# A change to a kernel

A Trainium2 kernel in raw Bass. Each change is traced through the code before it is run; then its result is given, and at the end why.

## The inputs

From the reference program:

~~~python
D_MODEL = 1024
BATCH = 1
SEQ = 256
DEPTH = 2
MEM_LEN = 256
EPS = 1e-6
N_EVEN = (DEPTH + 1) // 2
N_ODD = DEPTH // 2
MLSTM_HEADS = 4
MLSTM_DQK = 64
MLSTM_DV = 128
MLSTM_CHUNK = 64
GATE_SOFTCAP = 15.0
SB_HEADS = 4
SB_DH = 128
SB_BLOCK = 128
GDN_HEADS = 8
GDN_DK = 128
GDN_DV = 128
GDN_CONV = 4
GDN_CHUNK = 64
XA_HEADS = 4
XA_DH = D_MODEL // XA_HEADS
D_FF = 4 * D_MODEL
ML_QK = MLSTM_HEADS * MLSTM_DQK
ML_V = MLSTM_HEADS * MLSTM_DV
SB_W = SB_HEADS * SB_DH
AB_SIZES = (ML_QK, ML_QK, ML_V, ML_V, MLSTM_HEADS, MLSTM_HEADS, SB_W, SB_W, SB_W)
AB_IN = sum(AB_SIZES)
AB_OUT = ML_V + SB_W
GDN_QK = GDN_HEADS * GDN_DK
GDN_VW = GDN_HEADS * GDN_DV
GDN_CONV_CH = 2 * GDN_QK + GDN_VW
C_SIZES = (GDN_CONV_CH, GDN_VW, GDN_HEADS, GDN_HEADS)
C_IN = sum(C_SIZES)
HEAD_DIM = 64
ROPE_DIM = HEAD_DIM // 4
ROPE_THETA = 500000.0
N_FOX_HEADS = 8
N_DSA_HEADS = 8
N_MOBA_HEADS = D_MODEL // HEAD_DIM
DSA_KV_RANK = 128
DSA_NOPE_DIM = HEAD_DIM - ROPE_DIM
DSA_V_DIM = HEAD_DIM
def setup_inputs(seed=0):
    out = dict(first_inputs(seed))
    for name, value in second_inputs(seed + 1).items():
        if name != "x":
            out[name + "_2"] = value
    return out
def setup_inputs(seed=0):
    import zlib
    import numpy as np
    out = dict(_drawn_inputs(seed))
    spreads = {}
    factors = {'ab_b_i': 8.0,
     'ab_head_gain': 5.139,
     'c_head_gain': 6.787,
     'xa_norm': 8.0,
     'mem_norm': 8.0,
     'attn_norm_2': 5.035,
     'ffn_norm_2': 4.976,
     'final_norm_2': 2.839,
     'g_ckv_2': 8.0,
     'conv_b_2': 8.0}
    for name, (base, spread) in spreads.items():
        noise = np.random.default_rng([zlib.crc32(name.encode()), seed]).standard_normal(out[name].shape)
        drawn = base * np.exp(spread * noise) if base else spread * noise
        out[name] = jnp.asarray(drawn.astype(out[name].dtype))
    for name, factor in factors.items():
        out[name] = (out[name] * factor).astype(out[name].dtype)
    return out
~~~

## The kernel

This version passes the check below. Parts that the changes do not touch are left out, as marked.

~~~python
from contextlib import ExitStack
import numpy as np
import concourse.bass as bass
from concourse import mybir
F32 = mybir.dt.float32
F32R = mybir.dt.float32r
I32 = mybir.dt.int32
ACT = mybir.ActivationFunctionType
ALU = mybir.AluOpType
AX = mybir.AxisListType.X
P = 128
T = 256
TT = T // P
D = 1024
C = D // P
# ... lines 16 to 22 left out
BANKS = 4
ML_H, SB_H, GD_H, XA_H, FOX_H, DSA_H, IDX_H, MOBA_H = 4, 4, 8, 4, 8, 8, 4, 16
FF = 4096
FF2 = 2816
FF2_C = FF2 // P
TOPK = 64
LEVELS = 7
def stream_plan():
    plan = []
    def add(name, k, m):
        plan.append((name, k * m // (P * P * PANEL)))
    add("ab_in", D, 3 * D); add("xk0", D, D); add("xv0", D, D); add("ab_out", D, D)
    for l in range(2):
# ... lines 36 to 39 left out
        add(f"w1_{l}", D, FF); add(f"w2_{l}", FF, D)
# ... lines 41 to 62 left out
def _small_columns():
    at = 0
    for name, n in (("mix_norm", 2 * C), ("ab_b_i", 1), ("ab_b_f", 1), ("w_if", C * 8), ("xa_norm", 2 * C), ("mem_norm", C), ("mlp_norm", 2 * C), ("final_norm", C),
                    ("attn_norm_2", 2 * C), ("ffn_norm_2", 2 * C), ("final_norm_2", C), ("ab_head_gain", ML_H),
                    ("c_head_gain", 1), ("c_conv_w", 24 * 4), ("conv_w_2", 2 * FF2_C * 3), ("conv_b_2", 2 * FF2_C),
# ... lines 68 to 73 left out
class Counts:
    def __init__(self, eng, sems):
        self.eng, self.sems, self.seen = eng, sems, {}
    def expect(self, name, n=1):
        self.seen[name] = self.seen.get(name, 0) + n
        return self.seen[name]
    def more(self, name, n=1):
        self.eng.wait_ge(self.sems(name), self.expect(name, n))
def build_program(nc, panels, consts_in, smalls_in, x_in, mem_in, pos_in, out):
    with ExitStack() as ctx:
        def sb(name, shape, dt=F32):
            return ctx.enter_context(nc.sbuf_tensor(name, shape, dt))
        sems = {}
        def sem(name):
            if name not in sems:
                sems[name] = ctx.enter_context(nc.semaphore(name))
            return sems[name]
# ... lines 91 to 99 left out
        xT = sb("xT", [P, C, T])
        spare_hi, x_hi = sb_over("spare_hi", "x_hi", [P, C, T], F32, F32R)
        spare_lo, x_lo = sb_over("spare_lo", "x_lo", [P, C, T], F32, F32R)
        memn, mem_hi = sb_over("memn", "mem_hi", [P, C, T], F32, F32R)
        mem_lo = sb("mem_lo", [P, C, T], F32R)
        sq = sb("sq", [P, C, T])
        scratch, mix_hi = sb_over("scratch", "mix_hi", [P, C, T], F32, F32R)
        mixT, mix_lo = sb_over("mixT", "mix_lo", [P, C, T], F32, F32R)
# ... lines 108 to 115 left out
        ps_act = ctx.enter_context(nc.psum_tensor("ps_act", [P, BANKS, 2 * T], F32))
        ps_dve = ctx.enter_context(nc.psum_tensor("ps_dve", [P, BANKS, 2 * T], F32))
# ... lines 118 to 140 left out
        def pair(ap):
            return ap.rearrange("p (a b) -> p a b", b=T)
        def spread_rows(ap):
            return ap.rearrange("p (a b) -> p a b", a=1).broadcast_to((ap.shape[0], 2, ap.shape[1]))
        def plain(ap):
            return ap.bitcast(F32)
# ... lines 147 to 177 left out
        gd_head_parts, gd_gate_parts = mix_hi[:, 4:6, :], mix_lo[:, 2:4, :]
        qk_sq = [area(8192 + 512 * i, 2, T) for i in range(GD_H)]
        conv_y = [sq[:, 2 * i:2 * i + 2, :] for i in range(4)]
# ... lines 181 to 197 left out
        rope_tmp = sq[:, 2:4, :]
# ... lines 199 to 208 left out
        h_hi, h_lo = area(0, 32, T, of=work_r), area(8192, 32, T, of=work_r)
        f_hi, f_lo = area(0, FF2_C, T, of=work_r), area(5632, FF2_C, T, of=work_r)
# ... lines 211 to 217 left out
        def _(sp):
# ... lines 219 to 221 left out
            sp.dma_start(xT[:, :, :], x_in).then_inc(sem("stream_here"), 16)
# ... lines 223 to 239 left out
            for c in range(0, C, 2):
                sp.wait_ge(sem("renewed"), C + c + 2)
                sp.dma_start(out[:, c:c + 2, :], xT[:, c:c + 2, :]).then_inc(sem("stored"), 16)
            sp.wait_ge(sem("stored"), 16 * C // 2)
        @block.gpsimd
        def _(pool):
            def low_part(s, n):
                pool.wait_ge(sem("hi_made"), n + 1)
                for half in range(2):
                    cs = slice(half * PANEL * P // 2, (half + 1) * PANEL * P // 2)
                    pool.tensor_tensor(ring_lo[:, s, cs], ring[:, s, cs], plain(ring_hi[:, s, cs]),
                                       ALU.subtract).then_inc(sem("lo_made"), 1)
            rounds = N_PANELS // RING
            with pool.Fori(0, rounds) as r:
                for s in range(RING):
                    low_part(s, r * RING + s)
# ... lines 256 to 275 stand in the diff
                ins = pe.matmul(o, lhsT, rhs, start=start, stop=stop, skip_group_check=True)
                mark(ins, full)
            def mark(ins, full):
                if full:
                    ins.then_inc(sem(f"{full}_full"), 1)
                elif state["used"]:
                    ins.then_inc(sem("panels_used"), 1)
                    state["used"] -= 1
            def flip(o, a, full=None):
                mark(pe.transpose(o, a, ident[0:a.shape[0], 0:a.shape[0]]), full)
            def low_ready(n, b):
                if b % (PANEL // 2) == 0:
# ... lines 288 to 295 stand in the diff
                    cols = slice(b * P, (b + 1) * P)
                    mm(half, ring_hi[:, s, cols], src[0][:, b, :], b == 0, False)
# ... lines 298 to 303 stand in the diff
                    o = bank(who, freed_by)
                    for m in range(m0, m0 + 2):
                        half, k = o[:, (m - m0) * T:(m - m0 + 1) * T], 0
                        while k < k_chunks:
                            n, b0 = divmod(state["block"], PANEL)
                            s, blocks = n % RING, min(PANEL - b0, k_chunks - k)
                            state["block"] += blocks
                            if m in skip:
                                pe.wait_ge(sem("lo_made"), 2 * n + 2)
                                state["used"] += 1
                                k += blocks
                                continue
                            arriving = need and m == 0
                            if b0 == 0 and not arriving:
                                pe.wait_ge(sem("hi_made"), n + 1)
                            for i in range(2):
                                for b in range(b0, b0 + blocks):
                                    kk, cols = k + b - b0, slice(b * P, (b + 1) * P)
                                    last = kk == k_chunks - 1
                                    if i == 0:
                                        if arriving and b == PANEL - 2 and between is not None:
                                            state["block"] -= blocks
                                            third = third_tile_ahead(who, src, between)
                                            state["block"] += blocks
                                        if arriving:
                                            need(kk)
                                            low_ready(n, b)
                                        if m != 2 or between is None or b >= PANEL - 2:
                                            mm(half, ring_hi[:, s, cols], src[0][:, kk, :], kk == 0, False)
                                            mm(half, ring_hi[:, s, cols], src[1][:, kk, :], False, False)
                                    if i == 1 and not arriving:
                                        low_ready(n, b)
                                    if i == (0 if arriving else 1):
                                        state["used"] += b == PANEL - 1
                                        full = last and (m == m0 + 1 or m + 1 in skip)
                                        mm(half, ring_lo[:, s, cols], src[0][:, kk, :], False, last,
                                           who if full else None)
                            k += blocks
                    if then and m0 == 0:
                        then()
                    if after:
                        after(m0 // 2)
            def project_tokens(who, freed_by, src, n_banks):
                for p in range(n_banks):
                    o = bank(who, freed_by)
# ... lines 349 to 353 left out
                    for t in range(TT):
# ... lines 355 to 359 left out
                        if t == 0:
                            pe.wait_ge(sem("lo_made"), 2 * (n + 2))
                        for k in range(C):
                            end = t == TT - 1 and k == C - 1
                            state["used"] += 2 if end else 0
# ... lines 365 to 370 stand in the diff
                    at = n * (2 * (32 // n) * (k // (32 // n)) + k % (32 // n))
                    mm(o[0:32 + n, 0:T], w[:, at:at + 32 + n], xT[:, k, :], k == 0, k == C - 1,
                       "dve" if k == C - 1 else None)
            def norm_sums(added=0):
                o = bank("act", "norm_used")
                chunks = ([0, 1] if added else []) + list(range(2 * added, C))
                for k in chunks:
                    if k == 0 and added:
                        told.more("squares_added")
                    elif k % 2 == 0:
                        told.more("squared")
                    mm(o[:, 0:T], ones, sq[:, k, :], k == 0, k == chunks[-1], "act" if k == chunks[-1] else None)
            def pairs_of(name):
                def need(k):
                    if k % 2 == 0:
                        told.more(name)
                return need
            x_parts, mix_parts = (x_hi, x_lo), (mix_hi, mix_lo)
            def softmax_heads(heads, scores, values):
                at = {}
                for s in range(heads + 3):
                    if s < heads:
                        scores(s, bank("dve", "smax"))
                    if 2 <= s < heads + 2:
                        h = s - 2
                        o = bank("act", "act_out")
                        at[h] = told.seen["act_out"]
# ... lines 398 to 402 left out
                    if s >= 3:
                        h = s - 3
                        pe.wait_ge(sem("act_out"), at[h])
                        o = bank("act", "mix_out")
                        parts = values(h)
                        p = probs_t[h % 2]
                        for n, (to, v) in enumerate(parts):
                            last = "act" if n == len(parts) - 1 else None
# ... lines 411 to 417 stand in the diff
                for s in range(pairs + 4):
                    if s < pairs:
                        o = [bank("dve", "smax") for _ in range(2)]
                        if bias:
                            for i in range(2):
# ... lines 423 to 429 left out
                    if 2 <= s < pairs + 2:
# ... lines 431 to 436 left out
                        at[s - 2] = told.seen["act_out"]
# ... lines 438 to 448 left out
                    if s >= 4:
                        p = s - 4
                        pe.wait_ge(sem("head_scaled"), told.seen["head_scaled"] - min(1, pairs + 3 - s))
                        head_cols[name, p] = state["act"] % BANKS
                        o = bank("act", "mix_lo")
                        for t in range(TT):
# ... lines 455 to 461 stand in the diff
            def memory_values(banks):
                project_tokens("act", "mem_values", mem_parts, banks)
            def xa():
                project("dve", "xa_q", x_parts, C, 8, need=pairs_of("stream_parts"), between=0,
                        then=lambda: norm_sums(added=4))
                pe.wait_ge(sem("xa_q"), told.seen["xa_q"])
# ... lines 468 to 474 left out
                            for c in range(2)]
                softmax_heads(XA_H, scores, values)
                out_project()
            def mlp(l):
                hidden_from[f"w1_{l}"] = state["dve"] % BANKS
# ... lines 480 to 493 stand in the diff
                mm(bank("dve", "roped"), rot, raw, True, True, "dve")
            def norm_and_gates_ab():
                pe.wait_ge(sem("ones_here"), 16)
                norm_sums()
                narrow("w_if", ML_H)
            project("dve", "ab_scaled", x_parts, C, 8, need=pairs_of("stream_parts"), then=norm_and_gates_ab)
# ... lines 500 to 532 left out
            def mlstm_products(s):
                if s in (2, 3):
                    project_tokens("act", "act_out", x_parts, 1)
                else:
                    project("dve", "ab_scaled", x_parts, C, 2)
            sb_at, sb_scaled_at = told.seen["act_out"], told.seen["ab_scaled"]
# ... lines 539 to 554 left out
            pe.wait_ge(sem("act_out"), told.seen["act_out"])
            pe.wait_ge(sem("ab_scaled"), told.seen["ab_scaled"] - 2)
# ... lines 557 to 569 left out
                if s == 0:
                    told.more("mem_parts", C // 2)
                if s < ML_H:
                    memory_keys(2)
            memory_values(1)
            for g in range(2):
# ... lines 576 to 582 stand in the diff
            def norm_and_gates_c():
                norm_sums(added=4)
                narrow("w_ba", GD_H)
            pick = const("pick").rearrange("p (h c) -> p h c", h=GD_H)
            def head_sums(i):
                if i == 9:
                    state["head_bank"] = bank("act", "norm_used")
                for h in {9: range(0, 4), 10: range(4, GD_H)}.get(i, ()):
                    told.more("squared")
                    mm(state["head_bank"][0:GD_H, :], pick[:, h, :], qk_sq[h], h == 0, h == GD_H - 1,
                       "act" if h == GD_H - 1 else None)
            project("dve", "conv", x_parts, C, 24, need=pairs_of("stream_parts"), between=1, then=norm_and_gates_c,
# ... lines 595 to 607 left out
            project("dve", "gate", x_parts, C, 8, after=with_gates)
            qk_at = told.seen["qk"] - GD_H
            def delta_prepare(half, s):
                if s < HALF:
                    h = half * HALF + s
                    gb_bank[h] = state["dve"] % BANKS
# ... lines 614 to 617 left out
                if s:
# ... lines 619 to 632 left out
                    prepared[h] = told.seen["act_out"]
            def delta_flips(half, g):
# ... lines 635 to 638 left out
                t_at[g] = told.seen["t_ready"]
            def delta_levels(half):
                for k in range(1, LEVELS):
                    y_at = {}
                    for g in range(2):
# ... lines 644 to 649 left out
                        y_at[g] = told.seen["y_ready"]
                        if k > 1:
                            who = "act" if g == 0 else "dve"
                            o = bank(who, f"turned{g}")
                            for j in range(4):
                                flip(o[:, j * P:(j + 1) * P], gd_t[:, 4 * g + j, :], who if j == 3 else None)
                    for g in range(2):
                        pe.wait_ge(sem("y_ready"), y_at[g])
                        if k > 1:
                            pe.wait_ge(sem(f"turned{g}"), told.seen[f"turned{g}"])
# ... lines 660 to 668 left out
                        t_at[g] = told.seen["t_ready"]
                inverted.append(told.seen["t_ready"])
            def delta_apply(half, step):
                if step == 0:
                    pe.wait_ge(sem("t_ready"), inverted[half])
                for hh in range(HALF):
# ... lines 675 to 689 left out
                    applied[hh] = told.seen["act_out"]
            def delta_sums(half, g):
                h = half * HALF + 2 * g
                pe.wait_ge(sem("osq"), osq_at + h + 2)
                mm(bank("act", "norm_used"), ones, sq[:, h:h + 2, :], True, True, "act")
# ... lines 695 to 698 left out
            osq_at = told.seen.get("osq", 0)
# ... lines 700 to 720 left out
            def norms_and_gates_even():
                o = bank("act", "norm_used")
                told.more("squares_added")
                for k in range(2):
                    mm(o[:, 0:T], ones, sq[:, k, :], k == 0, k == 1)
# ... lines 726 to 730 left out
            project("act", "act_out", x_parts, C, 4, need=pairs_of("stream_parts"), between=1,
                    then=norms_and_gates_even)
            rope_from = told.seen["act_out"]
            project("dve", "ckv_raw", x_parts, C, 2, skip=(1,))
# ... lines 735 to 741 left out
            told.more("squared")
            mm(bank("act", "norm_used")[:, 0:T], ones, sq[:, 0, :], True, True, "act")
            project("act", "act_out", x_parts, C, 4)
            dq_at = told.seen["act_out"]
            pe.wait_ge(sem("roped"), told.seen["roped"])
# ... lines 747 to 762 left out
            project("dve", "fox_qk", x_parts, C, 8)
            project_tokens("act", "act_out", x_parts, 2)
            pe.wait_ge(sem("fox_qk"), told.seen["fox_qk"])
            rotate(ev[:, EV_DQ:EV_DQ + 2, :], dq_at)
            rotate(ev[:, EV_DQ + 2:EV_DQ + 4, :], dq_at)
            pe.wait_ge(sem("act_out"), told.seen["act_out"])
# ... lines 769 to 773 left out
            feats = attend("fox", FOX_H // 2,
                           lambda p, r: (ev[r, EV_FQ + p, :], ev[r, EV_FK + p, :]),
                           lambda h: [fv[:, k * 8 + h, :] for k in range(2)], bias=fox_bias)
            pe.wait_ge(sem("roped"), told.seen["roped"])
            pe.wait_ge(sem("dsa_keys"), told.seen["dsa_keys"])
# ... lines 779 to 781 left out
            out_project_chunks(feats)
            ffn(0)
            project("dve", "moba_qk", x_parts, C, 16, need=pairs_of("stream_parts"), between=0,
                    then=lambda: norm_sums(added=4))
# ... lines 786 to 789 left out
            pe.wait_ge(sem("roped"), told.seen["roped"])
            pe.wait_ge(sem("act_out"), told.seen["act_out"])
            told.more("values_ones")
            feats = attend("moba", MOBA_H // 2, lambda p, r: (mo_q[r, p, :], mo_k[r, p, :]),
                           lambda h: [mo_v[:, k * 16 + h, :] for k in range(2)])
            out_project_chunks(feats)
            ffn(1)
            norm_sums(added=3)
        @block.scalar
        def _(act):
            told = Counts(act, sem)
            state = {"n": 0, "norm": 0, "split": 0}
            said, last = {}, []
            def tell(ins, name):
                said[name] = said.get(name, 0) + 1
                ins.then_inc(sem(name), 1)
                last[:] = [name]
            def settle():
                if last:
                    act.wait_ge(sem(last[0]), said[last[0]])
            def step(ins):
                tell(ins, "act_step")
                settle()
            def reach(stage, i=0):
                while state["split"] <= min(FIRST[stage] + i + LEAD, N_PANELS - 1):
# ... lines 815 to 817 left out
                    tell(act.activation(ring_hi[:, n % RING, :], ring[:, n % RING, :], ACT.Copy), "hi_made")
            def take():
                n = state["n"]
                state["n"] += 1
                settle()
                act.wait_ge(sem("act_full"), n + 1)
                return ps_act[:, n % BANKS, :]
            def copy_out(dst, scale=1.0, name="act_out", cols=2 * T, func=ACT.Copy):
                src = take()[:, 0:cols]
                if len(dst.shape) == 3:
                    src = src.rearrange("p (a b) -> p a b", b=dst.shape[2])
                tell(act.activation(dst, src, func, scale=scale), name)
            def squares(stage, k, added=0, gain=None, parts=None):
                for c in range(0, C, 2):
# ... lines 832 to 846 stand in the diff
                if not loaded:
                    log_exp()
                o = take()
                r = rstd[0:rows, state["norm"] % 2, 0:cols]
                state["norm"] += 1
                step(act.activation(r, o[0:rows, 0:cols], ACT.Ln, bias=eps[0:rows, :], scale=mean))
                tell(act.activation(r, r, ACT.Exp, scale=-0.5), "rstd")
# ... lines 854 to 865 left out
            def attend(pairs, chunk):
                for s in range(pairs + 4):
# ... lines 868 to 878 left out
                    if s >= 4:
                        tell(act.activation(mix_hi[:, chunk + s - 4, :], take()[:, 0:T], ACT.Copy), "mix_hi")
            def logs(dst, src):
                log_exp()
                step(act.activation(dst, src, ACT.Abs))
                step(act.activation(dst, dst, ACT.Exp, scale=-1.0))
# ... lines 885 to 891 left out
            def xa(l):
# ... lines 893 to 896 left out
                squares(f"xo{l}", C, 4, parts=small("mlp_norm")[:, l * C:(l + 1) * C])
            def hidden_bank():
                n = state["hidden"]
                state["hidden"] += 1
                return ps_dve[:, n % BANKS, :]
            def mlp(l):
# ... lines 903 to 905 left out
                for m in range(0, FF // P, 2):
# ... lines 907 to 909 left out
                    settle()
                    step(act.activation(o, o, ACT.Square))
                    tell(act.activation(h_hi[:, m:m + 2, :], pair(o), ACT.Copy), "hidden_hi")
                squares(f"w2_{l}", FF // P, 4, small("final_norm") if l else None,
                        both_gain[:, :] if l else small("mix_norm")[:, C:2 * C])
            def ffn(l):
# ... lines 916 to 918 left out
                for m in range(FF2_C):
# ... lines 920 to 924 left out
                    tell(act.activation(f_hi[:, m, :], u, ACT.Copy), "ff_hi")
                squares(f"down{l}", FF2_C, 3 if l else 4, parts=None if l else small("attn_norm_2")[:, C:2 * C])
            log_exp()
            act.wait_ge(sem("stream_here"), 16)
            for c in range(0, C, 2):
                tell(act.activation(sq[:, c:c + 2, :], xT[:, c:c + 2, :], ACT.Square), "squared")
# ... lines 931 to 935 left out
            act.activation(r(3), r(3), ACT.Tanh, scale=1.0 / 15)
# ... lines 937 to 941 left out
            def values_ab(dst):
                o = pair(take())
                for t in range(TT):
                    ins = act.activation(dst[:, t, :], o[:, t, :], ACT.Copy, scale=norm_col[:, t:t + 1])
# ... lines 946 to 953 left out
            for c in range(0, C, 2):
                tell(act.activation(sq[:, c:c + 2, :], scratch[:, c:c + 2, :], ACT.Square), "squared")
            told.more("gate_scans")
            tell(act.activation(r(2), r(6), ACT.Exp), "gate_rows")
            for s in range(SB_H + 2):
# ... lines 959 to 963 left out
                if s < SB_H:
                    o = pair(take())
                    logs(sb_l[s % 2], o)
                    tell(act.activation(sb_z[s % 2], o, ACT.Copy), "sb_z")
# ... lines 968 to 989 left out
            for g in range(2):
                told.more("ml_h", 2)
                tell(act.activation(sq[:, 2 * g:2 * g + 2, :], hm[:, 2 * g:2 * g + 2, :], ACT.Square), "squared")
# ... lines 993 to 997 left out
            squares("ab_out", C, 4, parts=small("xa_norm")[:, 0:C])
# ... lines 999 to 1008 left out
            settle()
# ... lines 1010 to 1013 left out
            for p in range(8):
                reach("c_in", 2 * p + 1)
                silu(p)
                if p == 1:
                    tell(act.activation(gd_sel.rearrange("p (h c) -> p h c", c=P), sel_wide, ACT.Copy), "sel_ready")
            settle()
            for h in range(GD_H):
                tell(act.activation(qk_sq[h], qkv4[:, 0:2, h, :], ACT.Square), "squared")
# ... lines 1022 to 1035 left out
            def delta_prepare(half, s):
                if s < HALF:
                    h = half * HALF + s
                    told.more("gb")
                    g_row = ps_dve[:, gb_bank[h], 0:T]
                    tell(act.activation(gd_gl[h % 2], g_row[:, P - 1:P], ACT.Copy), "act_step")
# ... lines 1042 to 1045 left out
                    settle()
                    tell(act.activation(gd_kc[h % 2], gd_cols[:, 0, h:h + 1], ACT.Exp, scale=-1.0,
                                   bias=gd_gl[h % 2]), "decays")
                if s:
# ... lines 1050 to 1053 left out
                    for j, (dst, scale) in enumerate((
# ... lines 1055 to 1057 left out
                        ins = act.activation(dst, o[:, j * P:(j + 1) * P], ACT.Copy, scale=scale)
# ... lines 1059 to 1065 left out
            def delta_apply(half, step):
                for hh in range(HALF):
# ... lines 1068 to 1072 left out
                    if step == 0:
                        act.activation(gd_y[:, 2 * hh, :], o[:, 0:P], ACT.Copy)
                        tell(act.activation(gd_y[:, 2 * hh + 1, :], o[:, P:2 * P], ACT.Copy, scale=-1.0), "act_out")
                    else:
                        act.activation(qkv4[:, 2, h, :], o[:, 0:T], ACT.Copy)
                        tell(act.activation(sq[:, h, :], o[:, 0:T], ACT.Square), "osq")
            for s in range(HALF + 1):
                delta_prepare(0, s)
            settle()
# ... lines 1082 to 1102 left out
            squares("c_out", C, 4, parts=small("xa_norm")[:, C:2 * C])
# ... lines 1104 to 1109 left out
            both = rstd[:, state["norm"] % 2, :]
            state["norm"] += 1
            told.more("norms_joined")
            act.activation(both[:, 0:T], o[:, 0:T], ACT.Ln, bias=eps, scale=1.0 / D)
            step(act.activation(both[:, T:2 * T], o[:, T:2 * T], ACT.Ln, scale=1.0 / D))
            tell(act.activation(both, both, ACT.Exp, scale=-0.5), "rstd")
# ... lines 1116 to 1123 left out
            tell(act.activation(sq[:, 0, :], ev[:, EV_CKV, :], ACT.Square), "squared")
            rsqrt(T, 1.0 / P)
            for p in range(2):
                reach("even_in", 2 * p + 7)
                copy_out(ev[:, EV_DQ + 2 * p:EV_DQ + 2 * p + 2, :], scale=0.125)
# ... lines 1129 to 1137 left out
            for p in range(2):
                reach("even_in", 2 * p + 19)
                o = pair(take())
                for t in range(TT):
                    ins = act.activation(fv[:, 8 * t + 4 * p:8 * t + 4 * p + 4, 0:64],
                                         o[:, t, :].rearrange("p (h d) -> p h d", d=64), ACT.Copy,
                                         scale=norm_col[:, t:t + 1])
                tell(ins, "act_out")
            tell(act.activation(sel_r.rearrange("p (h c) -> p h c", c=P), sel_wide, ACT.Copy), "sel_ready")
# ... lines 1147 to 1149 left out
            squares("even_out", C, 4, parts=small("ffn_norm_2")[:, 0:C])
# ... lines 1151 to 1154 left out
            for p in range(4):
                reach("odd_in", 2 * p + 17)
                o = pair(take())
                for t in range(TT):
                    ins = act.activation(mo_v[:, 16 * t + 4 * p:16 * t + 4 * p + 4, 0:64],
                                         o[:, t, :].rearrange("p (h d) -> p h d", d=64), ACT.Copy,
                                         scale=norm_col[:, t:t + 1])
                tell(ins, "act_out")
            reach("odd_out")
            attend(MOBA_H // 2, 0)
            squares("odd_out", C, 4, parts=small("ffn_norm_2")[:, C:2 * C])
            ffn(1)
            rsqrt(T, 1.0 / D)
        @block.vector
        def _(dve):
            told = Counts(dve, sem)
            state = {"n": 0, "norm": 0}
            said, last = {}, []
            def tell(ins, name):
                said[name] = said.get(name, 0) + 1
                ins.then_inc(sem(name), 1)
                last[:] = [name]
            def settle():
                if last:
                    dve.wait_ge(sem(last[0]), said[last[0]])
            def step(ins):
                tell(ins, "dve_step")
                settle()
            def take():
                n = state["n"]
                state["n"] += 1
                settle()
                dve.wait_ge(sem("dve_full"), n + 1)
                return ps_dve[:, n % BANKS, :]
            def factors(cols, mean=1.0 / D, rows=P, keep=None):
                n = norm_banks[state["norm"]]
                f = rstd[0:rows, state["norm"] % 2, 0:cols]
                m = ps_act[0:rows, n % BANKS, 0:cols]
                state["norm"] += 1
                settle()
# ... lines 1195 to 1197 left out
                keep = f if keep is None else keep
                tell(dve.scalar_tensor_tensor(keep, m, 1.5, f, ALU.add, ALU.mult), "norm_used")
                settle()
# ... lines 1201 to 1203 left out
            def norm_columns(f, diag):
                for t in range(TT):
                    tell(dve.tensor_tensor_reduce(diag, f[:, t * P:(t + 1) * P], ident, 1.0, 0.0, ALU.mult, ALU.add,
                                                  norm_col[:, t:t + 1]), "norm_columns")
                    settle()
            def renorm(x, gain, name, f=None, cs=slice(0, C)):
                if f is None:
                    f = factors(T)
                for c in range(cs.start, cs.stop):
                    tell(dve.scalar_tensor_tensor(x[:, c, :], x[:, c, :], gain[:, c:c + 1], f, ALU.mult, ALU.mult),
                         name)
            def in_parts(hi, lo, x, cs, name):
# ... lines 1216 to 1228 stand in the diff
                tell(ins, "stream_parts")
            def residual(gain=None, add=0):
                def add_squares(c):
                    told.more("to_add")
                    if c:
                        settle()
                        tell(dve.tensor_tensor(sq[:, 0:2, :], sq[:, 0:2, :], sq[:, c:c + 2, :], ALU.add),
                             "squares_added" if c == 2 * add - 2 else "dve_step")
                lag = 2 if gain is None else 4
                for c in range(0, C, 2):
# ... lines 1239 to 1248 stand in the diff
                for c in range(0, C, 2):
                    if drained[c // 2]:
                        told.more("mix_out", drained[c // 2])
                    in_parts(mix_hi, mix_lo, mixT, slice(c, c + 2), "mix_parts")
            def mix_half(p0):
                for c in (2 * p0, 2 * p0 + 2):
                    in_parts(mix_hi, mix_lo, mixT, slice(c, c + 2), "mix_parts")
            def attend(name, pairs, mask, chunk):
                for s in range(pairs + 5):
                    if s < pairs:
# ... lines 1259 to 1267 left out
                        settle()
                        tell(dve.tensor_scalar(m[:, 4:8], m[:, 0:4], -1.0, None, ALU.mult), "pair_max")
                    if s >= 5:
# ... lines 1271 to 1273 left out
                        tell(dve.tensor_tensor(mix_lo[:, chunk + p, :], o, plain(mix_hi[:, chunk + p, :]), ALU.subtract),
                             "mix_lo")
# ... lines 1276 to 1301 left out
            def rope(raw, cos=cosT[:, :], sin=sinT[:, :]):
                o = pair(take())
# ... lines 1304 to 1306 left out
            def causal_mask(name):
                return pair(const(name))
            xa_gain, mlp_gain, ffn_gain = small("xa_norm"), small("mlp_norm"), small("ffn_norm_2")
            zero = const("zero")
            def xa(l):
                first = take()
                f = spread(factors(T), 2)
                for p in range(4):
                    o = pair(take() if p else first)
                    tell(dve.scalar_tensor_tensor(xq[:, 2 * p:2 * p + 2, :], o, (D // XA_H) ** -0.5, f, ALU.mult,
                                                  ALU.mult), "xa_q")
                softmax_heads(XA_H, pair(zero.broadcast_to((P, TT * T))))
                mix_parts([1, 1, 1, 1])
                residual(mlp_gain[:, l * C:(l + 1) * C], add=4)
            def mlp(l, gain=None):
                f = spread(factors(T), 2)
                assert state["n"] % BANKS == hidden_from[f"w1_{l}"]
                for m in range(0, FF // P, 2):
                    o = pair(take())
# ... lines 1326 to 1328 left out
                    tell(dve.tensor_tensor(h_lo[:, cs, :], o, plain(h_hi[:, cs, :]), ALU.subtract), "hidden")
                residual(gain, 4 if gain is not None else 3)
            def ffn(l, gain, add):
                f = spread(factors(T), 2)
                w = small("conv_w_2").rearrange("p (l m j) -> p l m j", l=2, j=3)[:, l]
                bias = small("conv_b_2")[:, l * FF2_C:(l + 1) * FF2_C]
                assert state["n"] % BANKS == hidden_from[f"up{l}"]
                for m in range(FF2_C):
                    y = ff_y[m % 4]
                    o = pair(take())
# ... lines 1339 to 1348 left out
                    tell(dve.tensor_tensor(f_lo[:, m, :], u, plain(f_hi[:, m, :]), ALU.subtract), "ff_hidden")
                residual(gain, add)
            def log_sigmoid(x, logs):
                return dve.scalar_tensor_tensor(logs, x, 0.0, logs, ALU.min, ALU.subtract)
            def gained(name, gain):
                w, j = narrow_pairs(name)
                for k in range(C):
                    wk = w[:, k // j, :, k % j, :]
                    ins = dve.tensor_scalar(wk, wk, gain[:, k:k + 1], None, ALU.mult)
# ... lines 1358 to 1360 left out
            for c in range(0, C, 2):
                stream(c, small("mix_norm")[:, 0:C])
# ... lines 1363 to 1366 left out
            def scaled(dst, o, scale=1.0):
                tell(dve.scalar_tensor_tensor(dst, pair(o), scale, f, ALU.mult, ALU.mult), "ab_scaled")
# ... lines 1369 to 1404 left out
            step(dve.scalar_tensor_tensor(r(0), r(3), 15.0, r(4), ALU.mult, ALU.subtract))
            step(dve.tensor_tensor_scan(r(1), one[0:ML_H, :], r(0), 0.0, ALU.mult, ALU.max))
            tell(dve.scalar_tensor_tensor(r(6), r(4), -1.0, r(1), ALU.mult, ALU.subtract), "gate_scans")
# ... lines 1408 to 1414 left out
            for s in range(SB_H + 1):
# ... lines 1416 to 1422 left out
                if s:
                    z = sb_z[(s - 1) % 2]
                    o = pair(take())
                    step(dve.tensor_tensor(z, z, o, ALU.subtract))
# ... lines 1427 to 1444 left out
            for s in range(ML_H + 1):
                if s + 1 < ML_H:
                    ml_rows(s + 1)
                if s < ML_H:
                    o = pair(take())
# ... lines 1450 to 1475 left out
            def conv(p):
                if p >= 4:
                    told.more("silu")
                o, y = pair(first if p == 0 else take()), conv_y[p % 4]
# ... lines 1480 to 1492 left out
            def row_parts(parts, rows, name):
                step(dve.tensor_copy(parts[0:GD_H, :, :], rows))
                tell(dve.tensor_tensor(parts[32:32 + GD_H, :, :], rows, plain(parts[0:GD_H, :, :]), ALU.subtract), name)
            first = take()
            f = spread(factors(T, keep=stream_f[:, :]), 2)
            for parts in (gd_head_parts, gd_gate_parts):
                dve.memset(plain(parts[0:40, :, :]), 0.0)
# ... lines 1500 to 1520 left out
            row_parts(gd_head_parts, pair(rows), "head_rows")
            conv(11)
            def gate_and_heads(i):
                tell(dve.tensor_tensor(gate[:, 2 * i:2 * i + 2, :], pair(take()), f, ALU.mult), "gate")
                for h in (2 * i, 2 * i + 1):
                    o = pair(take())
# ... lines 1527 to 1536 left out
            def mix_heads(half):
                for g in range(2):
# ... lines 1539 to 1541 left out
                    step(dve.scalar_tensor_tensor(v, v, small("c_head_gain"), pair(f), ALU.mult, ALU.mult))
                    tell(dve.tensor_tensor(mixT[:, h:h + 2, :], v, gate[:, h:h + 2, :], ALU.mult), "mixed")
            for half in range(2):
                def cut(k, g):
                    settle()
                    tell(dve.tensor_tensor(gd_b[:, 4 * g:4 * g + 4, :], gd_at[:, 4 * g:4 * g + 4, :],
                                      spread(levels[:, k, :], 4), ALU.mult), "b_ready")
                def renew(m, g):
                    o = take().rearrange("p (j b) -> p j b", b=P)
                    m = m[:, 4 * g:4 * g + 4, :]
                    tell(dve.tensor_tensor(m, m, o, ALU.subtract), "t_ready")
                def first_level(g):
# ... lines 1554 to 1556 left out
                    dve.tensor_tensor(gd_tt[:, gs, :], spread(ident, 4), gd_b[:, gs, :], ALU.subtract)
                    tell(dve.tensor_tensor(gd_t[:, gs, :], spread(ident, 4), o, ALU.subtract), "t_ready")
# ... lines 1559 to 1592 left out
            mix_parts([0, 0, 0, 0])
# ... lines 1594 to 1596 left out
            n = norm_banks[state["norm"]]
            F, both = stream_f[:, :], rstd[:, state["norm"] % 2, :]
            state["norm"] += 1
            m = ps_act[:, n % BANKS, :]
            settle()
# ... lines 1602 to 1617 left out
            cos_f, sin_f = sq[:, 4, :], sq[:, 5, :]
# ... lines 1619 to 1637 left out
                    else:
                        ins = dve.scalar_tensor_tensor(idx_acc[:, t, :], rr, iw[:, t, ih:ih + 1], idx_acc[:, t, :],
                                                       ALU.mult, ALU.add)
                    step(ins)
                dve.sem_inc(sem("idx_used"), 1)
            step(dve.scalar_tensor_tensor(idx_acc, idx_acc, 0.0625, causal, ALU.mult, ALU.add))
            for g in range(2):
                tell(dve.tensor_tensor(dk[:, 2 * g:2 * g + 2, :], pair(take()), spread(ev[:, EV_KR, :], 2), ALU.add),
                     "dsa_keys")
            for i in range(TOPK // 8):
                for t in range(TT):
                    ins = dve.max(top8[:, t, :], idx_acc[:, t, :])
                step(ins)
                for t in range(TT):
                    ins = dve.match_replace(idx_acc[:, t, :], top8[:, t, :], idx_acc[:, t, :], -3e38)
                step(ins)
                renorm(xT, small("final_norm"), "renewed", both[:, 0:T], slice(i, i + 1))
                if i == 0:
# ... lines 1656 to 1659 left out
                elif i == 4:
                    step(dve.tensor_scalar(r(0), r(3), -1.0, None, ALU.mult))
                    step(dve.memset(plain(rows_r), 0.0))
                elif i == 6:
                    step(dve.tensor_copy(rows_r[0:8, :], r(0)))
                    tell(dve.tensor_tensor(rows_r[32:40, :], r(0), plain(rows_r[0:8, :]), ALU.subtract), "gate_rows")
                if i % 2:
                    at = (EV_FQ if i < 4 else EV_FK) + 2 * (i // 2 % 2)
                    tell(dve.scalar_tensor_tensor(ev[:, at:at + 2, :], pair(take()), 0.125 if i < 4 else 1.0,
# ... lines 1669 to 1679 left out
            for n in range(8):
                raw = (mo_q if n < 4 else mo_k)[:, 2 * (n % 4):2 * (n % 4) + 2, :]
                tell(dve.scalar_tensor_tensor(raw, pair(take()), 0.125 if n < 4 else 1.0, spread(f, 2), ALU.mult,
# ... lines 1683 to 1689 left out
            renorm(xT, small("final_norm_2"), "renewed")
# ... lines 1691 to 1698 left out
def weight_stream(i):
# ... lines 1700 to 1706 left out
    for l in range(2):
        w = i["w_up_2"][l].reshape(D, 2, FF2_C, P).transpose(0, 2, 1, 3)
        up.append(w.reshape(D, 2 * FF2))
# ... lines 1710 to 1718 left out
    parts = []
    for name, n in stream_plan():
        b = blocks_of(np.concatenate(out[name], axis=1))
        assert len(b) == n * PANEL, (name, len(b), n)
        parts.append(b)
    s = np.concatenate(parts).reshape(-1, PANEL, P, P).transpose(0, 2, 1, 3)
    return np.ascontiguousarray(s).reshape(-1, P, PANEL * P)
def small_operands(i):
# ... lines 1727 to 1736 left out
    put("conv_w_2", i["conv_w_2"].reshape(2, 3, FF2_C, P).transpose(3, 0, 2, 1))
# ... lines 1738 to 1806 left out
~~~

## The check

Each version is built for the chip and then run in the instruction-level simulator with its race detector on. The run must end, and the outputs must be finite and agree with the reference within bounds. A version can fail by a data race, a semaphore race, a deadlock, NaN or inf, wrong values, a read of memory that it has not written, or a refusal by the build. The simulator fills memory that was never written with NaN and refuses most reads of bytes that still belong to an earlier tile. The race detector takes semaphore waits and drains, with what follows from them, as order. Queue order serves between TensorE's matmuls and transposes, except in the row-tile case below; on another engine it does not order a compute instruction's write after an earlier compute instruction's read, whatever the distance. It also counts as data races, when nothing orders them, two engines on one PSUM bank and 32-partition quadrant, reads included; two matmuls from different row tiles of one tiling mode into one bank and quadrant; and two Pool instructions in which different Q7 cores both read or both write the same 16 partitions, the cores being counted from each operand's start partition. A wait on an engine's compute instruction covers its earlier compute instructions. Most reads of SBUF or PSUM bytes last written under another tensor's name are refused, padding included.

## Change 1, to the kernel above

~~~diff
--- before.py
+++ after.py
@@ -256,20 +256,22 @@
             for n in range(rounds * RING, N_PANELS):
                 low_part(n % RING, n)
         hidden_from = {}
-        norm_banks = []
+        norm_banks, resid_banks = [], []
         @block.tensor
         def _(pe):
             told = Counts(pe, sem)
             state = {"head": 0, "block": 0, "used": 0, "act": 0, "dve": 0}
             owner = {"act": [], "dve": []}
+            def freed(last):
+                name, value = last
+                pe.wait_ge(sem(name), value)
             def bank(who, freed_by):
                 n = state[who]
                 state[who] += 1
                 if freed_by == "norm_used":
                     norm_banks.append(n)
                 if n >= BANKS:
-                    name, value = owner[who][n - BANKS]
-                    pe.wait_ge(sem(name), value)
+                    freed(owner[who][n - BANKS])
                 owner[who].append((freed_by, told.expect(freed_by)))
                 return (ps_act if who == "act" else ps_dve)[:, n % BANKS, :]
             def mm(o, lhsT, rhs, start, stop, full=None):
@@ -288,8 +290,7 @@
                     pe.wait_ge(sem("lo_made"), 2 * n + 1 + (b > 0))
             def third_tile_ahead(who, src, between):
                 n, s = state[who] + between, (state["block"] // PANEL + 2) % RING
-                name, value = owner[who][n - BANKS]
-                pe.wait_ge(sem(name), value)
+                freed(owner[who][n - BANKS])
                 pe.wait_ge(sem("hi_made"), state["block"] // PANEL + 3)
                 half = (ps_act if who == "act" else ps_dve)[:, n % BANKS, 0:T]
                 for b in range(PANEL - 2):
@@ -298,6 +299,8 @@
                     mm(half, ring_hi[:, s, cols], src[1][:, b, :], False, False)
                 return n
             def project(who, freed_by, src, k_chunks, m_tiles, need=None, skip=(), then=None, after=None, between=None):
+                if freed_by == "stream_kept":
+                    resid_banks.append(state[who] % BANKS)
                 for m0 in range(0, m_tiles, 2):
                     if m0 == 2 and between is not None:
                         assert state[who] == third
@@ -365,6 +368,8 @@
                             mm(half, src[0][:, k, ts], lo[:, :, k, :], False, k == C - 1, who if end else None)
             def narrow(name, n):
                 told.more(name + "_gained")
+                if "stream_kept" in told.seen:
+                    pe.wait_ge(sem("stream_kept"), told.seen["stream_kept"])
                 o = bank("dve", "gate_sums")
                 w = small(name)
                 for k in range(C):
@@ -411,7 +416,7 @@
                             mm(o[:, to:to + T], v(0), p[:, 0:T], True, False)
                             mm(o[:, to:to + T], v(1), p[:, T:2 * T], False, True, last)
             def out_project():
-                project("dve", "resid", mix_parts, C, 8, need=pairs_of("mix_parts"))
+                project("dve", "stream_kept", mix_parts, C, 8, need=pairs_of("mix_parts"))
             def attend(name, pairs, keys, values, bias=None):
                 at = {}
                 feats = told.seen.get("mix_lo", 0)
@@ -455,7 +460,7 @@
                             flip(o[:, t * P:(t + 1) * P], pair_out[p % 2][:, t * P:(t + 1) * P], "act" if t else None)
                 return feats
             def out_project_chunks(feats):
-                project("dve", "resid", mix_parts, C, 8, need=lambda k: pe.wait_ge(sem("mix_lo"), feats + k + 1))
+                project("dve", "stream_kept", mix_parts, C, 8, need=lambda k: pe.wait_ge(sem("mix_lo"), feats + k + 1))
             mem_parts = (mem_hi, mem_lo)
             def memory_keys(tiles, after=None):
                 project("act", "mem_keys", mem_parts, C, tiles, after=after)
@@ -480,14 +485,14 @@
                 project("dve", "hidden", x_parts, C, FF // P, need=pairs_of("stream_parts"), between=0,
                         then=lambda: norm_sums(added=4))
                 at = told.seen["hidden"] - FF // P // 2
-                project("dve", "resid", (h_hi, h_lo), FF // P, C,
+                project("dve", "stream_kept", (h_hi, h_lo), FF // P, C,
                         need=lambda k: pe.wait_ge(sem("hidden"), at + k // 2 + 1) if k % 2 == 0 else None)
             def ffn(l):
                 hidden_from[f"up{l}"] = state["dve"] % BANKS
                 project("dve", "ff_hidden", x_parts, C, 2 * FF2_C, need=pairs_of("stream_parts"), between=0,
                         then=lambda: norm_sums(added=4))
                 at = told.seen["ff_hidden"] - FF2_C
-                project("dve", "resid", (f_hi, f_lo), FF2_C, C,
+                project("dve", "resid" if l else "stream_kept", (f_hi, f_lo), FF2_C, C,
                         need=lambda k: pe.wait_ge(sem("ff_hidden"), at + k + 1))
             def rotate(raw, at, made="act_out"):
                 pe.wait_ge(sem(made), at)
@@ -576,7 +581,7 @@
                 told.more("squared")
                 mm(bank("act", "norm_used"), ones, sq[:, 2 * g:2 * g + 2, :], True, True, "act")
             memory_values(3)
-            project("dve", "resid", mix_parts, C, 8,
+            project("dve", "stream_kept", mix_parts, C, 8,
                     need=lambda k: told.more("mix_parts", 3 if k == 0 else 1) if k in (0, 2) else None)
             xa()
             mlp(0)
@@ -832,15 +837,19 @@
                     reach(stage, -(-(c + 2) * k // PANEL) - 1)
                     told.more("resid")
                     if parts is not None:
-                        for i in (c, c + 1):
-                            ins = act.activation(x_hi[:, i, :], xT[:, i, :], ACT.Copy, scale=parts[:, i:i + 1])
+                        o = pair(ps_dve[:, (resid_banks[0] + c // 2) % BANKS, :])
+                        for i in range(2):
+                            ins = act.activation(x_hi[:, c + i, :], o[:, i, :], ACT.Copy, scale=parts[:, c + i:c + i + 1])
                         tell(ins, "stream_hi")
+                        told.more("stream_kept")
                     tell(act.activation(sq[:, c:c + 2, :], xT[:, c:c + 2, :], ACT.Square),
                          "to_add" if c < 2 * added else "squared")
                     for i in (c, c + 1) if gain is not None else ():
                         ins = act.activation(memn[:, i, :], xT[:, i, :], ACT.Square, scale=gain[:, i:i + 1])
                     if gain is not None:
                         tell(ins, "gained_squares")
+                if parts is not None:
+                    resid_banks.pop(0)
             def log_exp():
                 act.preload_act_table_set("natural_log_exp_and_others")
             def rsqrt(cols, mean, rows=P, loaded=False):
@@ -1216,13 +1225,10 @@
                 settle()
                 step(dve.tensor_copy(hi[:, cs, :], x[:, cs, :]))
                 tell(dve.tensor_tensor(lo[:, cs, :], x[:, cs, :], plain(hi[:, cs, :]), ALU.subtract), name)
-            def stream(c, gain, hi_by_act=False):
-                if hi_by_act:
-                    told.more("stream_hi")
-                for i in () if hi_by_act else (c, c + 1):
+            def stream(c, gain):
+                for i in (c, c + 1):
                     ins = dve.tensor_scalar(x_hi[:, i, :], xT[:, i, :], gain[:, i:i + 1], None, ALU.mult)
-                if not hi_by_act:
-                    step(ins)
+                step(ins)
                 for i in (c, c + 1):
                     ins = dve.scalar_tensor_tensor(x_lo[:, i, :], xT[:, i, :], gain[:, i:i + 1],
                                                    plain(x_hi[:, i, :]), ALU.mult, ALU.subtract)
@@ -1239,10 +1245,16 @@
                     if 0 <= c - lag < 2 * add:
                         add_squares(c - lag)
                     o = pair(take())
-                    tell(dve.tensor_tensor(xT[:, c:c + 2, :], xT[:, c:c + 2, :], o, ALU.add), "resid")
                     if gain is None:
+                        tell(dve.tensor_tensor(xT[:, c:c + 2, :], xT[:, c:c + 2, :], o, ALU.add), "resid")
                         continue
-                    stream(c, gain, hi_by_act=True)
+                    tell(dve.tensor_tensor(o, xT[:, c:c + 2, :], o, ALU.add), "resid")
+                    told.more("stream_hi")
+                    for i in range(2):
+                        ins = dve.scalar_tensor_tensor(x_lo[:, c + i, :], o[:, i, :], gain[:, c + i:c + i + 1],
+                                                       plain(x_hi[:, c + i, :]), ALU.mult, ALU.subtract)
+                    tell(ins, "stream_parts")
+                    tell(dve.tensor_copy(xT[:, c:c + 2, :], o), "stream_kept")
                 for c in range(C - lag, 2 * add, 2):
                     add_squares(c)
             def mix_parts(drained):
~~~

### Trace

Step 1. The hunks, in order.
- Build lists: `resid_banks` joins `norm_banks`; `freed` wraps the owner wait.
- `third_tile_ahead`: same wait through `freed`.
- `project`: appends `state[who] % BANKS` when `freed_by == "stream_kept"`.
- `narrow`: adds a PE wait on `stream_kept`.
- `out_project`, `out_project_chunks`, `mlp`, `ffn(0)` and the direct ab_out project: bank release renamed from `resid` to `stream_kept`. `ffn(1)` keeps `resid`.
- ScalarE `squares`: with `parts`, x_hi comes from the ps_dve bank; then a wait on `stream_kept` before the Square of xT; a pop at the end.
- VectorE `stream`: the `hi_by_act` path goes.
- `residual`: the sum goes in place into PSUM `o`, x_lo comes from `o`, then xT is copied from `o`, telling `stream_kept`.

Step 2. Is `freed` the same wait as before? It unpacks `(name, value)` and calls `pe.wait_ge(sem(name), value)`. The owner index `n - BANKS` is unchanged in both callers. Equivalent.

Step 3. Do `resid_banks` entries match `squares` calls with `parts`? PE projects under `stream_kept`, in order: ab_out, xa(0), mlp(0), the c_out project, xa(1), mlp(1), even `out_project_chunks`, ffn(0), odd `out_project_chunks`: nine. ScalarE calls with `parts`: ab_out, xo0, w2_0, c_out, xo1, w2_1, even_out, down0, odd_out: nine. down1 has `parts=None if l`, matching `"resid" if l else "stream_kept"`. The c_out project and second xa/mlp calls stand in left-out lines; the printed helpers fit them. The tensor block is traced before the scalar block, as `hidden_from` already needs.

Step 4. Is the bank index right for each pair? `project` records `state["dve"] % BANKS` before its loop, and one `bank` call is made per m0 = 0, 2, 4, 6. These projects have no `then` or `after` to take a bank between. With a start of 3, the banks are 3, 0, 1, 2, and `(resid_banks[0] + c // 2) % BANKS` for c = 0, 2, 4, 6 gives 3, 0, 1, 2. VectorE's `take` follows the same sequence.

Step 5. First pair, c = 0. VectorE: `take` settles and waits `dve_full`; `o = xT + o` tells `resid` 1; `told.more("stream_hi")` blocks. ScalarE: passes `resid` 1, writes x_hi from `o`, tells `stream_hi` 1, waits `stream_kept` 1. VectorE: x_lo from `o` and x_hi, tells `stream_parts`; copies xT, tells `stream_kept` 1. ScalarE: squares xT into sq, tells `to_add` 1. No cycle. A same-engine read after write is not made safe by VectorE's own DRAIN, by the Trainium skill's VectorE page; here `resid` → ScalarE → `stream_hi` orders the sum before both reads of `o`.

Step 6. Can two engines meet in that PSUM bank? The PSUM page makes ScalarE and VectorE reads collide too. ScalarE reads `o` only between `resid` and `stream_hi`; VectorE is held on `stream_hi` throughout, and afterwards ScalarE touches only xT and sq. PE rewrites the bank only past `freed(("stream_kept", v))`, which follows the copy, itself after `stream_hi`. All three are ordered.

Step 7. Middle and last trips. At c = 4, `add_squares(0)` waits `to_add` 1, which needs only `stream_kept` 1, already issued. At c = 6, `add_squares(2)` waits `to_add` 2, settles on the second pair's... more exactly, on the last tell, `stream_kept` 3, then adds. After the loop come c = 4 and 6, waiting `to_add` 3 and 4, after `stream_kept` 3 and 4. `squares_added` still falls at c = 6. Each c gives one increment of each of `resid`, `stream_hi`, `stream_kept` and `to_add`, so ScalarE's and VectorE's counts agree.

Step 8. Could ScalarE's added wait stall `reach` and thus PE? The wait is met by VectorE with no PE help once `resid` is out: x_lo and the copy need only `stream_hi`. The next pair's `reach` runs after that. It delays panels but adds no dependence on a later PE instruction. The body of `reach` is left out in part.

Step 9. PE's bank counts. Each gained residual expects 4 more of `stream_kept`, and VectorE tells exactly 4. For ffn(1), PE's own `resid` count now starts at 0 while the semaphore already stands at 36, so waits for 1..4 would pass too early. Does anyone use them? Its four tiles take four distinct banks, and the only work after it is `norm_sums(added=3)`, on `bank("act", ...)`. Those owner entries are never awaited.

Step 10. `third_tile_ahead` with between=0 waits on the second residual pair's `stream_kept`; with between=1 on the third's, the second going to `narrow`. Both appear before the last chunks' `need`, and VectorE reaches them unaided.

Step 11. The moved xT write: who read xT under `stream_parts` alone? Formerly `resid` preceded `stream_parts`; now the copy follows it. `narrow` reads `xT[:, k, :]` on PE as moving operand. Its new line waits on `told.seen["stream_kept"]`, the whole expected count: 16 for w_ba after four projects, 24 in the even layer if called there. `expect` has already run for all those tiles. For w_if the key is absent and xT comes from the input load. The norm sums read sq, written after `stream_kept`. ScalarE's `memn` squares also follow its wait. SP's store waits on `renewed`. Parts of `norms_and_gates_even` are left out.

Step 12. Later VectorE users of xT: `factors` and `take` both settle on the last tell, which postdates `stream_kept`. For write after read, the tensor_copy of pair c comes after the sum's read of xT by `stream_hi`; ScalarE's earlier squares of xT were covered by `to_add` or by the unchanged chain before each residual.

Step 13. x_hi's overwrite: old PE readers of x_parts. ScalarE still writes after `resid`, which follows `dve_full` of a later PE project; PE matmuls complete in order. x_lo likewise.

Step 14. Operand legality. The sum has one PSUM input and fp32 PSUM output at the same addresses; the scalar_tensor_tensor has `o` in PSUM and x_hi in SBUF; the copy is PSUM to SBUF. The PSUM page allows at most one PSUM tensor input and 4-byte writes. VectorE writes leave the has_written bits alone, and the bank's next user starts with `kk == 0` or `k == 0` as start, so the left sum is overwritten.

Step 15. `stream(c, gain)` now always makes x_hi with a `step`; the printed caller passes two arguments. Values are the same: x_hi and x_lo come from the fp32 sum that xT receives.

Step 16. No fault follows from the printed lines. The riskiest new access is PE's `narrow` reading xT after the late copy, closed by `pe.wait_ge(sem("stream_kept"), told.seen["stream_kept"])`; next is ScalarE's read of the ps_dve bank, closed by VectorE's `told.more("stream_hi")` and PE's `stream_kept` release. The forecast is a pass, with left-out lines as the remaining doubt.

Verdict before the run: it passes the check (chance of passing: 87 in 100).

### Result

The version passed the check. It also gave the right result on a Trainium2 chip.

## Why change 1 passed

A near version failed with a data race:

~~~text
PsumBankConflict: PSUM bank conflict (core 0): DVE READ(ps_dve) and the earlier Activation READ(ps_dve) both use PSUM bank 6, partitions 0-31, and nothing orders them: the earlier instruction is Activation instruction #123 and engine DVE is only synchronized with Activation instructions through #121.
Prior Instruction I-14690 : ACT Activation out=[dt.float32@xT_set:[[2048, 128], [1, 512]]] in=[dt.float32@ps_dve_set+1024:[[2048, 128], [1, 512]], 0, 1, 0] func=ActivationFunctionType.Copy  update:S[stream_kept]++1
[cut]
~~~

From that version to this one (the hunks that bear on the fault; 6 others are left out):

~~~diff
--- before.py
+++ after.py
@@ -845,9 +842,7 @@
                             ins = act.activation(x_hi[:, c + i, :], o[:, i, :], ACT.Copy, scale=parts[:, c + i:c + i + 1])
                         tell(ins, "stream_hi")
-                    tell(act.activation(sq[:, c:c + 2, :], o, ACT.Square), "to_add" if c < 2 * added else "squared")
-                    if parts is not None:
-                        tell(act.activation(xT[:, c:c + 2, :], o, ACT.Copy), "stream_kept")
-                        if gain is not None:
-                            settle()
+                        told.more("stream_kept")
+                    tell(act.activation(sq[:, c:c + 2, :], xT[:, c:c + 2, :], ACT.Square),
+                         "to_add" if c < 2 * added else "squared")
                     for i in (c, c + 1) if gain is not None else ():
                         ins = act.activation(memn[:, i, :], xT[:, i, :], ACT.Square, scale=gain[:, i:i + 1])
@@ -1264,5 +1255,5 @@
                                                        plain(x_hi[:, c + i, :]), ALU.mult, ALU.subtract)
                     tell(ins, "stream_parts")
-                state["kept"] += 0 if gain is None else C // 2
+                    tell(dve.tensor_copy(xT[:, c:c + 2, :], o), "stream_kept")
                 for c in range(C - lag, 2 * add, 2):
                     add_squares(c)
~~~

The easiest place to break is the residual's PSUM bank, now shared by both engines. VectorE writes `dve.tensor_tensor(o, xT[:, c:c + 2, :], o, ALU.add)`; ScalarE reads that bank for x_hi after `told.more("resid")`; VectorE then waits `told.more("stream_hi")` before it reads `o` for x_lo. ScalarE's last read of the bank carries `stream_hi`, so the two reads cannot overlap.

The near version kept ScalarE on the bank after `stream_hi`: its Square and `tell(act.activation(xT[:, c:c + 2, :], o, ACT.Copy), "stream_kept")` read `o` as well. The message names that Copy, #123, against a VectorE read of bank 6, with VectorE synchronized only through #121, likely the second x_hi Copy that tells `stream_hi`. The VectorE read is likely the x_lo `scalar_tensor_tensor`; the message does not name it. The offset +1024 is two 512-element banks into `ps_dve`, which gives bank 6 if `ps_act` holds the first four.

This version gives the copy to VectorE, `dve.tensor_copy(xT[:, c:c + 2, :], o)`, and ScalarE squares xT after `told.more("stream_kept")`. The rule, that two engines' reads of one bank and quadrant collide, is in the message, and the Trainium skill's PSUM page states it for reads against reads too.

The trace in hindsight. The forecast was right. Step 6 decided it, with step 5's order. Some details are false. Step 6: "ScalarE touches only xT and sq"; where `gain` is given it also writes `memn`, though that is not the bank. Step 10: "with between=1 on the third's" holds for the `conv` projection only; the even one uses `project("act", ...)`, so its owner is an `act` bank. Step 11: "16 for w_ba after four projects"; ab_out, `xa` and `mlp(0)` are three, so 12. Step 14: "starts with `kk == 0` or `k == 0`" leaves out the bank that `third_tile_ahead` takes next, whose first matmul has `b == 0` as start; the left sum is overwritten there too.

Steps 3, 8 and 11 rested partly on left-out lines (the c_out project and the second `xa` and `mlp` calls, `reach`, `norms_and_gates_even`). The simulator run and, separately, the chip's right result leave no failure from them in those runs.

To carry over. When a sum stays in a PSUM bank for two engines to read, list each engine's every read and write of that bank and check that the semaphore handed over sits on its last one before the other engine's turn, or on a later compute instruction of the same engine, or behind a wait or an explicit drain of that engine that covers it, since two reads collide as well.
